# A change to a kernel

A Trainium2 kernel in raw Bass. Each change is traced through the code before it is run; then its result is given, and at the end why.

## The inputs

From the reference program:

~~~python
D_MODEL = 1024
BATCH = 1
SEQ = 512
DEPTH = 2
PLE_DIM = 256
N_EVEN = (DEPTH + 1) // 2
N_ODD = DEPTH // 2
DA_HEADS = 4
DA_HEAD_DIM = 64
DA_V_DIM = 2 * DA_HEAD_DIM
DA_QK_WIDTH = DA_HEADS * 2 * DA_HEAD_DIM
DA_WIDTH = DA_HEADS * DA_V_DIM
HG_HEADS = 4
HG_KDIM = 128
HG_VDIM = 128
HG_KWIDTH = HG_HEADS * HG_KDIM
HG_WIDTH = HG_HEADS * HG_VDIM
HG_CHUNK = 64
DL_HEADS = 16
DL_HEAD_DIM = D_MODEL // DL_HEADS
DL_PAIRS = ((128, 1), (512, 4), (2048, 16))
FFN_DIM = 4 * D_MODEL
ROPE_THETA = 500000.0
ROT_DIM = 64 // 4
ALPHA = (2 * DEPTH) ** 0.25
BETA = (8 * DEPTH) ** -0.25
LN_EPS = 1e-5
Q_BLOCK = 128
DEPTH_2 = 1
GRID_W = 64
N_MEM = 256
EPS = 1e-6
ATT_HEADS = 8
ATT_KV_HEADS = 2
ATT_HEAD_DIM = 64
ATT_WIDTH = ATT_HEADS * ATT_HEAD_DIM
KV_WIDTH = ATT_KV_HEADS * ATT_HEAD_DIM
ROPE_THETA_2 = 10000.0
SGU_GROUPS = 4
SGU_WIDTH = 512
SGU_GROUP_CH = SGU_WIDTH // SGU_GROUPS
SGU_CHUNK = 128
IN_COLS = ATT_WIDTH + 2 * KV_WIDTH + 2 * SGU_WIDTH + 2 * D_MODEL
TOP_K = 2
def setup_inputs(seed=0):
    out = dict(first_inputs(seed))
    for name, value in second_inputs(seed + 1).items():
        if name != "x":
            out[name + "_2"] = value
    return out
def setup_inputs(seed=0):
    import zlib
    import numpy as np
    out = dict(_drawn_inputs(seed))
    spreads = {}
    factors = {'da_lambda': 7.727,
     'da_subln_g': 7.756,
     'hg_lb_logits': 8.0,
     'hg_norm_g': 7.515,
     'ple_norm_g': 3.038,
     'g_q_2': 8.0,
     'g_k_2': 5.934,
     'sgu_ln_b_2': 5.336,
     'g_cross_2': 3.749,
     'g_mem_2': 2.675,
     'b_rg_2': 35.388,
     'b_re_2': 39.403}
    for name, (base, spread) in spreads.items():
        noise = np.random.default_rng([zlib.crc32(name.encode()), seed]).standard_normal(out[name].shape)
        drawn = base * np.exp(spread * noise) if base else spread * noise
        out[name] = __import__('jax').numpy.asarray(drawn.astype(out[name].dtype))
    for name, factor in factors.items():
        out[name] = (out[name] * factor).astype(out[name].dtype)
    return out
~~~

## The kernel

This version passes the check below. Parts that the changes do not touch are left out, as marked.

~~~python
import itertools
import numpy as np
import concourse.bass as bass
from concourse import mybir
from contextlib import ExitStack
F32 = mybir.dt.float32
F32R = mybir.dt.float32r
U32 = mybir.dt.uint32
ACT = mybir.ActivationFunctionType
ALU = mybir.AluOpType
AX = mybir.AxisListType
P = 128
S = 512
NT = S // P
D = 1024
DEPTH = 2
FFN = 4 * D
# ... lines 18 to 20 left out
N_MEM = 256
N_EXPERTS = 16
D_EXPERT = 512
HALF = 512
# ... lines 25 to 31 left out
C_CAUSAL = C_IDENT + P
# ... lines 33 to 84 left out
        self.after = None
        self.release = "bank_free"
        self.set0 = None
        self.banked = False
        self.chunks = [chunk0 + kc * j for j in range(len(srcs))]
class Plan:
    def __init__(self):
        self.groups, self.n_pieces, self.n_banks, self.done, self.freed = [], 0, 0, [], []
        self.before = []
    def place(self, body, trips=1):
        dn, db = sum(len(g.srcs) for g in body), sum(g.banks for g in body)
        first = True
        for _ in range(trips):
# ... lines 98 to 109 left out
            first = False
# ... lines 111 to 122 left out
class Steps:
    def __init__(self, eng, sem):
        self.eng, self.sem, self.n, self.i, self.stride = eng, sem, 0, None, 0
    def mark(self, ins):
        self.n += 1
        ins.then_inc(self.sem, 1)
        return self.n
    def wait(self, n=None):
        self.eng.wait_ge(self.sem, at(self.n if n is None else n, self.stride, self.i))
# ... lines 132 to 139 left out
def bass_two_blocks(nc, t, consts, route_consts, tokens, slot_y, out):
    ctx = ExitStack()
    with ctx:
# ... lines 143 to 145 left out
        def sem(name):
            if name not in sems:
                sems[name] = ctx.enter_context(nc.semaphore(name.replace(".", "_")))
            return sems[name]
# ... lines 150 to 157 left out
        XT, HT = (xt_h, xt_l), (ht_h, ht_l)
# ... lines 159 to 189 left out
        banks = ctx.enter_context(nc.psum_tensor("bank", [P, 8, HALF], F32))
        bank = [banks[:, b, :] for b in range(8)]
# ... lines 192 to 206 left out
        hg_g = small[:, o_hgg:o_hgg + P]
# ... lines 208 to 227 left out
        plan = Plan()
# ... lines 229 to 234 left out
        m0_hf, m0_hq, m0_hi, m0_hg = plan.place([
            Group("hf", pieces(w_in0, 2048), "feat", XT), Group("hq", pieces(w_in0, 1536), "feat", XT),
            tok("hi", w_in0, 2560), tok("hg", w_in0, 3072)])
        m0_q, m0_k, m0_v = plan.place([tok("q0", w_in0, 0), tok("k0", w_in0, 512), tok("v0", w_in0, 1024)])
# ... lines 239 to 242 left out
        HID = 8
        NQ = FFN // (HID * P)
# ... lines 245 to 256 left out
        def tail_groups(layer, w_out, hid0):
            outp = plan.place([tok("out0", w_out, 0), tok("out1", w_out, HALF)])
            wp = t["ple_w_proj"][layer]
            proj = plan.place([tok("proj0", wp, 0, lhs=HT), tok("proj1", wp, HALF, lhs=HT)])
            for g in proj:
                g.release, g.set0, g.banked = "freed_by_act", outp[1].set0, True
            ffn = ffn_groups(layer, hid0)
            wg = t["ple_w_gate"][layer]
            gate = plan.place([tok("gate0", wg, 0), tok("gate1", wg, HALF)])
            return outp, ffn, proj, gate
# ... lines 267 to 271 left out
        tail1 = tail_groups(1, t["od_w_out"][0], NQ * HID)
        tail1[0][0].set0, tail1[0][1].set0 = 0, 4
        for g in tail1[2]:
            g.set0 = tail1[0][1].set0
        m2_q, m2_kv = plan.place([tok("q2", w_in2, 0),
                                  Group("kv2", pieces(w_in2, 512, 256, 4), "tok", XT, kc=4, width=256)])
        m2_sv, m2_su = plan.place([tok("sv", w_in2, 1280), tok("su", w_in2, 768)])
# ... lines 279 to 282 left out
        for g in (m2_sv, m2_su, *m2_gates):
            g.release = "freed_by_act"
        for g in (m2_sv, m2_su, m2_gates[0]):
            g.set0, g.banked = m2_q.set0, True
        SIDE = m2_kv.set0
        ckv = t["w_ckv_2"][0]
        c_k, c_v, c_q = plan.place([Group("ck", pieces(ckv, 0), "feat", HT, toks=N_MEM),
                                    tok("cv", ckv, HALF, lhs=HT, banks=2),
                                    Group("cq", pieces(t["w_cq_2"][0], 0), "feat", XT)])
        c_q.release = c_k.release = "freed_by_act"
        c_k.set0 = c_q.set0 = m2_out[1].set0
# ... lines 294 to 299 stand in the diff
            g = Group(kind, [lambda e, j=j: w[e, j] for j in range(4)], "slot", None, banks=len(banks))
            g.bank = banks
            return g
        def tile_groups():
            return [slot_group("gate", wg, (0,)), slot_group("up", wu, (1,)), slot_group("down", wd, (3, 4))]
# ... lines 305 to 312 left out
        def used(n, i, dn, trips=2):
            name, base = plan.done[n]
            if i is None:
# ... lines 316 to 320 left out
        def freed(g, i):
            if i is None:
                return plan.freed[plan.before[g.g]]
            name, nxt = plan.freed[g.g - 2 + g.dg]
            name2, after = plan.freed[g.g - 2 + 2 * g.dg]
# ... lines 326 to 345 left out
        HI, HG = area(6144, NT, HALF), area(8192, NT, HALF)
# ... lines 347 to 352 left out
        q_stage, k_stage, d_v = (spare[:, 2048 * k:2048 * (k + 1)].rearrange("p (t d) -> p t d", t=NT) for k in range(3))
# ... lines 354 to 362 left out
        XN = area(0, NT, D)
# ... lines 364 to 371 left out
        c_ot, c_probs, c_pt, MEM = area(0, 2, NT, P), area(1024, 3, 2, S), area(8192, 2, 2, S), area(10240, 2, D)
# ... lines 373 to 391 left out
        un = Count()
        for name, k in (("diff", 16), ("dilated", 32), ("gqa", 16), ("cross", 8)):
            un.add(name, k)
        ot = Count()
# ... lines 396 to 410 left out
        diff_steps = [Step(pair(d_qt, d_kt, h, i, (i + 1) * P, h), (i + 1) * P, strip(C_CAUSAL, i),
# ... lines 412 to 420 left out
        cross_steps = [Step([(c_qt[:, h, toks_of(i + c)], c_kt[:, h, :]) for c in range(2)], N_MEM, None,
# ... lines 422 to 471 left out
        def _(sp):
# ... lines 473 to 488 left out
            def tail(groups):
                outp, ffn, proj, gate = groups
# ... lines 491 to 523 left out
            sp.wait_ge(sem("bank_full"), c_v.b + c_v.banks)
# ... lines 525 to 544 left out
        def _(pool):
# ... lines 546 to 561 left out
            def tail(layer, mixer):
                pool.wait_ge(sem("at_out"), un.start[mixer])
# ... lines 564 to 577 left out
            pool.wait_ge(sem("src_ready"), src.start["m2"] + NT)
# ... lines 579 to 581 left out
            pool.wait_ge(sem("ot_lo"), ot.start["cross"])
            load(MEM, t["mem_2"][0].rearrange("(t p) d -> p t d", p=P), "mem_in")
            pool.wait_ge(sem("ot_lo"), ot.start["cross"] + 4)
# ... lines 585 to 607 left out
        def _(act):
# ... lines 609 to 633 left out
            def attention(name, steps, probs, pt, ot_dst=None, extra=None):
                s0, n = un.start[name], len(steps)
                per = n // ot_chunks.get(name, 1)
                def exps(k):
                    w = steps[k]
                    if k >= 4:
                        act.wait_ge(sem("at_out"), s0 + k - 3)
                    if w.mask is None and k >= 3:
                        act.wait_ge(sem("at_trans"), s0 + k - 2)
                    for c in range(2):
                        p = probs[:, k % 3, c, 0:w.keys]
                        act.wait_ge(sem("at_max"), 2 * (s0 + k) + c + 1)
                        nc.scalar.activation(p, p if w.mask is not None else bank[2 * (k % 2) + c][:, 0:w.keys], ACT.Exp,
                                             scale=1.0 if w.mask is None else -1.0, bias=neg_max[:, k % 4, c:c + 1],
                                             accum_out=row_sum[:, k % 4, c:c + 1]).then_inc(sem("at_prob"), 1)
                def copy_pt(k):
                    w = steps[k]
                    act.wait_ge(sem("at_trans"), s0 + k + 1)
                    if k >= 2:
                        act.wait_ge(sem("at_values"), s0 + k - 1)
                    nc.scalar.copy(pt[:, k % 2, :, 0:w.keys], banks[:, T_BANK:T_BANK + 2, 0:w.keys])\
                        .then_inc(sem("at_ptcopy"), 1)
                def out_chunk(hp):
                    act.wait_ge(sem("ot_done"), hp + 1)
                    nc.scalar.copy(ot_dst[0][:, hp, :], bank[O_BANK][:, :]).then_inc(sem("ot_hi"), 1)
                for k in range(n + OT_LAG + 1):
                    if TRANS <= k < n + TRANS:
                        copy_pt(k - TRANS)
                    if k < n:
                        exps(k)
                    if ot_dst is not None and k >= OT_LAG and (k - OT_LAG) % per == per - 1:
                        out_chunk((k - OT_LAG) // per)
                    if extra:
                        extra(k)
            def pairs(name, steps, probs, pt, work):
                s0, n, h0, o0 = un.start[name], len(steps), pair_start[name], ot.start[name]
                def exps(k):
# ... lines 671 to 675 left out
                    for c in range(2):
                        p = probs[:, k % 3, c, 0:w.keys]
                        act.wait_ge(sem("at_max"), 2 * (s0 + k) + c + 1)
                        nc.scalar.activation(p, p if w.mask is not None else bank[2 * (k % 2) + c][:, 0:w.keys], ACT.Exp,
                                             scale=1.0 if w.mask is None else -1.0, bias=neg_max[:, k % 4, c:c + 1],
                                             accum_out=sums[:, k % 8, c:c + 1]).then_inc(sem("at_prob"), 1)
                for k in range(n + OT_LAG):
# ... lines 683 to 691 left out
                    if k >= 7 and k % 4 == 3:
                        hp = (k - 7) // 4
                        act.wait_ge(sem("at_out"), s0 + 4 * hp + 4)
# ... lines 695 to 712 left out
            def square_sums(name, src_v, tiles, waits, junk=JUNK, c=0):
# ... lines 714 to 719 left out
            def tail(layer, groups):
                outp, ffn, proj, gate = groups
# ... lines 722 to 731 left out
                    act.wait_ge(sem("bank_full"), g.b + i + 1)
                    nc.scalar.copy(E_[:, i, k * HALF:(k + 1) * HALF], bank[g.set0 + i][:, :])\
                        .then_inc(sem("freed_by_act"), 1)
# ... lines 735 to 759 left out
                square_sums(f"e{layer}", E_, NT, lambda i: [(sem("freed_by_act"), plan.freed[proj[1].g][1] - 3 + i)], c=8)
# ... lines 761 to 766 left out
                        act.wait_ge(sem("bank_full"), at(g.b + m + 1, g.db, i))
# ... lines 768 to 784 left out
                    act.wait_ge(sem("bank_full"), g.b + i + 1)
# ... lines 786 to 811 left out
                def last_sigmoid(i):
                    sigmoid(1, i)
                    if layer:
                        square_tile("m2", X[:, i, :], i, (sem("x2"), i + 1))
# ... lines 816 to 820 left out
                if layer:
                    square_tile("m2", X[:, 2, :], 2, (sem("x2"), 3))
# ... lines 823 to 841 left out
            for h in range(4):
                act.wait_ge(sem("bank_full"), m0_hf.b + h + 1)
                nc.scalar.activation(SGF[:, h, :], bank[m0_hf.set0 + h][:, :], ACT.Sigmoid).then_inc(sem("freed_by_act"), 1)
            split_for(m0_hq)
            for h in range(4):
                act.wait_ge(sem("bank_full"), m0_hq.b + h + 1)
                nc.scalar.activation(SGQ[:, h, :], bank[m0_hq.set0 + h][:, :], ACT.Sigmoid).then_inc(sem("hg.sq"), 1)
# ... lines 849 to 858 left out
            def take(g, dst):
                for i in range(NT):
                    act.wait_ge(sem("bank_full"), g.b + i + 1)
                    nc.scalar.copy(dst[:, i, :], bank[g.set0 + i][:, :]).then_inc(sem("freed_by_act"), 1)
# ... lines 863 to 865 left out
            for i in range(NT):
                act.wait_ge(sem("bank_full"), m0_hg.b + i + 1)
                nc.scalar.activation(SGG[:, i, :], bank[m0_hg.set0 + i][:, :], ACT.Sigmoid).then_inc(sem("hg.sg"), 1)
# ... lines 869 to 905 left out
                    act.wait_ge(sem("bank_full"), g.b + i + 1)
                    nc.scalar.activation(dst[:, i, :], bank[g.set0 + i][:, :], ACT.Gelu_apprx_tanh)\
                        .then_inc(sem("freed_by_act"), 1)
# ... lines 909 to 912 left out
                    act.wait_ge(sem("bank_full"), g.b + i + 1)
                    nc.scalar.activation(dst[:, i, :], bank[g.set0 + i][:, :], ACT.Sigmoid)\
                        .then_inc(sem("freed_by_act"), 1)
# ... lines 916 to 954 left out
            def cross_square(i):
                square_tile("cross", X[:, i, :], i, (sem("bank_free"), plan.freed[m2_out[1].g][1] - 3 + i))
# ... lines 957 to 960 left out
            hi_tile("cross", 0)
# ... lines 962 to 964 left out
            hi_tile("cross", 1)
# ... lines 966 to 968 left out
            hi_tile("cross", 2)
            split(n + 5, None, 0)
            hi_tile("cross", 3)
# ... lines 972 to 975 left out
                    act.wait_ge(sem("bank_full"), g.b + m + 1)
                    nc.scalar.activation(dst[:, m, :], bank[g.set0 + m][:, 0:n], ACT.Copy, scale=scale)\
                        .then_inc(sem("freed_by_act"), 1)
# ... lines 979 to 989 left out
            for i in range(NT):
                square_tile("moe", X[:, i, :], i, (sem("bank_free"), plan.freed[c_o[1].g][1] - 3 + i), moe_junk[:, :])
# ... lines 992 to 1011 left out
                act.wait_ge(sem("bank_full"), at(g.b + half + 1, g.db, i))
# ... lines 1013 to 1026 left out
                act.wait_ge(sem("bank_full"), at(gate.b + 1, gate.db, i))
# ... lines 1028 to 1059 left out
        def _(dve):
# ... lines 1061 to 1080 left out
                dve.wait_ge(sem("bank_full"), at(g.b + k + 1, g.db, i))
# ... lines 1082 to 1088 left out
            def evacuate(g, dst, cols=slice(0, HALF)):
                for i in range(g.banks):
                    V.tensor_copy(dst[:, i, cols], full(g, i)[:, 0:g.width]).then_inc(sem("bank_free"), 1)
# ... lines 1092 to 1122 left out
            def tile_stats(name, g_k, i):
                dve.wait_ge(sem("bank_free"), plan.freed[g_k][1] - 3 + i)
# ... lines 1125 to 1157 left out
            def rope_heads(g, stage, tmp0, last):
# ... lines 1159 to 1161 left out
                dve.wait_ge(sem("bank_free"), plan.freed[g.g][1])
# ... lines 1163 to 1180 left out
            def attention(name, steps, probs, finish, ot_dst=None, extra=None):
                s0, n = un.start[name], len(steps)
                per = n // ot_chunks.get(name, 1)
                def output(k):
                    dve.wait_ge(sem("at_values"), s0 + k + 1)
                    own.do(V.reciprocal(inv_sum[:, k % 2, :], row_sum[:, k % 4, :]))
                    if ot_dst is not None and k % per == 0 and k // per >= 2:
                        dve.wait_ge(sem("ot_done"), k // per - 1)
                    finish(k, steps[k], inv_sum[:, k % 2, :])
                for k in range(n + OT_LAG + 1):
                    if k < n:
                        row_max(s0, k, steps[k], probs)
                    if VALUES <= k < n + VALUES:
                        output(k - VALUES)
                    if ot_dst is not None and k >= OT_LAG and (k - OT_LAG) % per == per - 1:
                        hp = (k - OT_LAG) // per
                        dve.wait_ge(sem("ot_hi"), ot.start[name] + hp + 1)
                        V.tensor_tensor(ot_dst[1][:, hp, :], bank[O_BANK][:, :],
                                        ot_dst[0][:, hp, :].bitcast(F32), ALU.subtract).then_inc(sem("ot_lo"), 1)
                    if extra:
                        extra(k)
            def pairs(name, steps, probs, work):
                s0, n, h0, o0 = un.start[name], len(steps), pair_start[name], ot.start[name]
                for k in range(n + OT_LAG):
                    if k < n:
                        row_max(s0, k, steps[k], probs)
                    if k % 4 == 0 and k:
                        hp = k // 4 - 1
                        dve.wait_ge(sem("at_prob"), 2 * (s0 + k))
# ... lines 1210 to 1213 left out
                        V.tensor_copy(work[:, 0, :].rearrange("p (s c d) -> p s c d", s=4, c=2),
                                      inv.unsqueeze(3).to_broadcast([P, 4, 2, 64])).then_inc(sem("at_inv"), 1)
                    if k >= 7 and k % 4 == 3:
                        hp = (k - 7) // 4
                        dve.wait_ge(sem("ot_hi"), o0 + hp + 1)
                        V.tensor_tensor(xt_or(name)[1][:, hp, :], work[:, 2, :], xt_or(name)[0][:, hp, :].bitcast(F32),
                                        ALU.subtract).then_inc(sem("ot_lo"), 1)
                    if k >= 6 and k % 4 == 2:
# ... lines 1222 to 1225 left out
                        V.tensor_tensor(work[:, 2, :], bank[V_BANK][:, :], work[:, 1, :], ALU.mult)\
                            .then_inc(sem("at_out"), 4)
# ... lines 1228 to 1231 left out
            def scaled(k, w, inv):
                V.tensor_tensor(w.out.rearrange("p (c d) -> p c d", c=2),
                                bank[V_BANK][:, 0:2 * w.dv].rearrange("p (c d) -> p c d", c=2),
                                inv.unsqueeze(2).to_broadcast([P, 2, w.dv]), ALU.mult).then_inc(sem("at_out"), 1)
            def difference(k, w, inv):
                own.mark(V.tensor_tensor(inv[:, 1:2], inv[:, 1:2], nlam, ALU.mult))
                own.do(V.tensor_scalar(w.out, bank[V_BANK][:, 0:P], inv[:, 0:1], None, ALU.mult))
                V.scalar_tensor_tensor(w.out, bank[V_BANK][:, P:2 * P], inv[:, 1:2], w.out, ALU.mult, ALU.add)\
                    .then_inc(sem("at_out"), 1)
                dve.wait_ge(sem("at_out"), un.start["diff"] + k + 1)
                square_sum(w.out, 16 + 4 * (k % NT) + k // NT)
            def tail(layer, groups):
                outp, ffn, proj, gate = groups
                ln1, ln2 = f"ln1_{layer}", f"ln2_{layer}"
                def residual(k, i):
                    g, cols = outp[k], slice(k * HALF, (k + 1) * HALF)
                    V.scalar_tensor_tensor(Y[:, i, cols], X[:, i, cols], ALPHA, full(g, i)[:, :], ALU.mult, ALU.add)\
                        .then_inc(sem("bank_free"), 1)
# ... lines 1250 to 1260 left out
                dve.wait_ge(sem("bank_free"), plan.freed[outp[0].g][1])
# ... lines 1262 to 1295 left out
                def add_to_y(k, m, i):
                    y = Y[:, m, k * HALF:(k + 1) * HALF]
                    V.tensor_tensor(y, full(ffn[2 + k], m, i)[:, :], y, ALU.add).then_inc(sem("bank_free"), 1)
# ... lines 1299 to 1311 left out
                dve.wait_ge(sem("bank_free"), plan.freed[last - 1][1])
# ... lines 1313 to 1332 left out
                def gated_e(k, i):
# ... lines 1334 to 1336 left out
                    V.tensor_tensor(TMP[:, i, :], TMP[:, i, :], E_[:, i, cols], ALU.mult).then_inc(sem("bank_free"), 1)
                    dve.wait_ge(sem("bank_free"), plan.freed[g.g][1] - 3 + i)
# ... lines 1339 to 1362 left out
                    tile_rms("m2", X[:, i, :], XN[:, i, :], GAIN[0], i)
                dve.wait_ge(sem("gain_a"), gain_a["m2"])
# ... lines 1365 to 1368 left out
                lo_tile("m2", 0)
# ... lines 1370 to 1374 left out
                lo_tile("m2", 1)
                gated_e(1, 3)
                lo_tile("m2", 2)
                norm(3)
                lo_tile("m2", 3)
# ... lines 1380 to 1407 left out
                dve.wait_ge(sem("freed_by_act"), h + 1)
# ... lines 1409 to 1413 left out
            for h in range(4):
                dve.wait_ge(sem("hg.sq"), h + 1)
                V.tensor_tensor(HQ[:, h, :], full(m0_hq, h)[:, :], SGQ[:, h, :], ALU.mult).then_inc(sem("bank_free"), 1)
            dve.wait_ge(sem("bank_free"), plan.freed[m0_hq.g][1])
# ... lines 1418 to 1429 left out
            def decays(h):
                b = by_chunk(SGF[:, h, :])
                own.mark(V.tensor_tensor(by_chunk(DMID), b, b[:, :, 31:32].to_broadcast(chunks), ALU.subtract))
                V.tensor_tensor(by_chunk(DEND), b[:, :, 63:64].to_broadcast(chunks), b, ALU.subtract)\
                    .then_inc(sem("hg.d"), 1)
            def operands(h):
# ... lines 1436 to 1440 left out
                own.mark(V.tensor_tensor(by_pair(QA, 0), by_pair(HQ[:, h, :], 0), by_pair(EB, 0), ALU.mult))
                own.mark(V.tensor_tensor(by_pair(QB, 1), by_pair(HQ[:, h, :], 1), by_pair(EB, 1), ALU.mult))
            def masked(h):
                dve.wait_ge(sem("hg.a"), h + 1)
                pair = cst[:, C_PAIR:C_PAIR + P].bitcast(U32).unsqueeze(1).to_broadcast([P, NT, P])
                own.mark(V.copy_predicated(AM.rearrange("p (t s) -> p t s", s=P), pair,
# ... lines 1447 to 1463 left out
            def rope(g, stage):
                dve.wait_ge(sem("freed_by_act"), plan.freed[g.g][1])
                v = stage.rearrange("p t (g d) -> p t g d", d=64)
                x1, x2 = v[:, :, :, 0:8], v[:, :, :, 8:16]
                temps = [side[:, 256 * k:256 * (k + 1)].rearrange("p (t g d) -> p t g d", t=NT, d=8) for k in range(4)]
                rotate(x1, x2, cos1.unsqueeze(2), sin1.unsqueeze(2), [P, NT, 8, 8], temps, [x1], [x2], None)
                tell(sem("roped"))
            decays(0)
            split_for(m0_hi)
            operands(0)
            split(m0_hg.n + LOOK, None, 0)
            for h, g in enumerate((m0_hg, m0_q, m0_k, m0_v)):
# ... lines 1476 to 1495 stand in the diff
                        dve.wait_ge(sem("hg.sg"), i + 1)
                        V.tensor_tensor(HG[:, i, :], full(m0_hg, i)[:, :], SGG[:, i, :], ALU.mult).then_inc(sem("bank_free"), 1)
            head_out(3)
            own.wait()
            dve.sem_inc(sem("hg.read"), 1)
            dve.sem_inc(sem("hg.stat"), 1)
            def hgrn_norm(k):
# ... lines 1503 to 1505 left out
                if 2 <= k < 6:
                    i = k - 2
                    for h in range(4):
                        hv = slice(h * P, (h + 1) * P)
                        ins = V.scalar_tensor_tensor(HI[:, i, hv], HI[:, i, hv], rs[:, 4 * i + h:4 * i + h + 1],
                                                     HG[:, i, hv], ALU.mult, ALU.mult)
# ... lines 1512 to 1517 left out
            attention("diff", diff_steps, d_probs, difference, extra=hgrn_norm)
# ... lines 1519 to 1522 left out
            for i in range(NT):
                for h in range(4):
                    hv, col = slice(h * P, (h + 1) * P), 16 + 4 * i + h
                    ins = V.scalar_tensor_tensor(d_o[:, i, hv], d_o[:, i, hv], rs[:, col:col + 1], sub_g, ALU.mult, ALU.mult)
# ... lines 1527 to 1539 left out
            dve.wait_ge(sem("bank_free"), plan.freed[m2_q.g][1])
# ... lines 1541 to 1553 left out
            for i in range(NT):
                ps = full(m2_kv, i)
                own.mark(V.tensor_copy(kst[:, i, :], ps[:, 0:P]))
                V.tensor_copy(g_v[:, i, :], ps[:, P:2 * P]).then_inc(sem("bank_free"), 1)
# ... lines 1558 to 1569 left out
            dve.wait_ge(sem("freed_by_act"), plan.freed[m2_sv.g][1])
# ... lines 1571 to 1581 left out
            V.tensor_tensor(SV, SV, sgu_b.unsqueeze(1).to_broadcast(over_tiles), ALU.add).then_inc(sem("sgu.vn"), 1)
            split(m2_gates[0].n + 1, None, 0)
            split(m2_gates[0].n + 2, None, 0)
            for i in range(NT):
                dve.wait_ge(sem("sgu_mm"), i + 1)
                dve.wait_ge(sem("freed_by_act"), plan.freed[m2_su.g][1] - 3 + i)
                for g in range(4):
                    cols = slice(g * P, (g + 1) * P)
                    ins = V.scalar_tensor_tensor(SU[:, i, cols], bank[SIDE + i][:, cols], b_s[:, g:g + 1], SU[:, i, cols],
# ... lines 1591 to 1602 left out
            for k, g in enumerate(m2_att):
                split_for(g)
                dve.wait_ge(sem("freed_by_act"), plan.freed[m2_gates[3].g][1])
                for i in range(NT):
                    V.tensor_tensor(GA[k][:, i, :], full(g, i)[:, :], GA[k][:, i, :], ALU.mult)\
                        .then_inc(sem("bank_free"), 1)
            split_for(m2_sgu[0])
            for i in range(NT):
                V.tensor_tensor(GB[:, i, 0:HALF], full(m2_sgu[0], i)[:, :], GB[:, i, 0:HALF], ALU.mult)\
                    .then_inc(sem("bank_free"), 1)
            dve.wait_ge(sem("bank_free"), plan.freed[m2_sgu[0].g][1])
            for i in range(NT):
                V.tensor_tensor(GA[0][:, i, :], GA[0][:, i, :], GB[:, i, 0:HALF], ALU.add)
            def merge(i):
                V.tensor_tensor(GB[:, i, HALF:D], full(m2_sgu[1], i)[:, :], GB[:, i, HALF:D], ALU.mult)\
                    .then_inc(sem("bank_free"), 1)
                dve.wait_ge(sem("bank_free"), plan.freed[m2_sgu[1].g][1] - 3 + i)
# ... lines 1620 to 1636 left out
            def add_to_x(g, k, i):
                cols = slice(k * HALF, (k + 1) * HALF)
                V.tensor_tensor(X[:, i, cols], full(g, i)[:, :], X[:, i, cols], ALU.add).then_inc(sem("bank_free"), 1)
# ... lines 1640 to 1644 left out
                tile_rms("cross", X[:, i, :], XN[:, i, :], GAIN[1], i)
# ... lines 1646 to 1652 left out
            lo_tile("cross", 0)
# ... lines 1654 to 1658 left out
            lo_tile("cross", 1)
            cross_norm(3)
            split(n + 4, None, 0)
            lo_tile("cross", 2)
            split(n + 5, None, 0)
            lo_tile("cross", 3)
# ... lines 1665 to 1697 left out
            V.tensor_tensor(logits, bank[LOGITS][:, 0:80].rearrange("p (t g) -> p t g", g=20),
                            r_bias.unsqueeze(1).to_broadcast([P, NT, 20]), ALU.add).then_inc(sem("rt_read"), 1)
            dve.wait_ge(sem("rt_read"), 1)
            wide = [P, NT, 4]
            def best(v, m, shifted, key, one_hot, signal=None):
                own.do(V.tensor_reduce(m, v, AX.X, ALU.max))
                ins = V.tensor_tensor(shifted, v, m.unsqueeze(2).to_broadcast(wide), ALU.subtract)
# ... lines 1705 to 1774 left out
            for k in range(2):
                js = slice(NT * k, NT * k + NT)
# ... lines 1777 to 1806 left out
                dve.wait_ge(sem("bank_full"), at(up.b + 1, up.db, i))
# ... lines 1808 to 1816 left out
            with dve.Fori(0, PAIRS) as i:
# ... lines 1818 to 1835 left out
                                       ALU.mult, ALU.add).then_inc(sem("final_x"), 1)
                if i:
                    normalised(i - 1)
            normalised(NT - 1)
# ... lines 1840 to 1846 stand in the diff
                js, ms_ = js or range(len(g.srcs)), range(g.banks)
# ... lines 1848 to 1854 stand in the diff
                            name, free = freed(g, i)
                            pe.wait_ge(sem(name), free)
                    if m == 0:
                        pe.wait_ge(sem("w_lo"), at(n + 1, g.dn, i))
                    wh = w_h[:, n % SLOTS, :].rearrange("p (c n) -> p c n", c=g.kc)
                    wl = w_l[:, n % SLOTS, :].rearrange("p (c n) -> p c n", c=g.kc)
                    if g.after in seam:
# ... lines 1862 to 1865 left out
                        elif j == 0 or chunk // 4 != (chunk - g.kc) // 4:
                            pe.wait_ge(sem("tr_lo"), tr.start[g.after] + 2 * m + chunk // 4 + 1)
                    elif g.after == "x":
                        if m == 0 and j in (0, 2):
                            pe.wait_ge(sem("tr_lo"), tr.start["x"] + (7 if j == 0 else 8))
                    elif g.after and (j == 0 or m == 0):
# ... lines 1872 to 1874 left out
                    for kk in range(g.kc):
# ... lines 1876 to 1879 left out
                        for p, (a, b) in enumerate(((hi_op, wh), (hi_op, wl), (lo_op, wh))):
                            first, last = j == kk == p == 0, j == last_piece and kk == g.kc - 1 and p == 2
                            if g.form == "tok":
                                mm = T.matmul(bank[set0 + m][:, 0:g.width], a[:, c, toks_of(m)], b[:, kk, :],
                                              start=first, stop=last)
                            else:
                                mm = T.matmul(bank[set0 + m][:, 0:g.toks], b[:, kk, m * P:(m + 1) * P],
                                              a[:, c, 0:g.toks], start=first, stop=last)
                    if j == last_piece:
                        mm.then_inc(sem("bank_full"), 1)
                    elif m == g.banks - 1:
# ... lines 1891 to 1893 left out
            def transpose_tile(name, src_tile, i):
                v = seam[name]
                pe.wait_ge(sem("src_ready"), src.start[name] + i + 1)
                if i < 2:
                    k = max(k for k in range(v.k) if plan.groups[k].set0 == v.first[0])
                    pe.wait_ge(sem(plan.freed[k][0]), plan.freed[k][1])
                elif v.own_banks:
                    pe.wait_ge(sem(plan.freed[v.k][0]), plan.freed[v.k][1] - (2 if i == 2 else 0))
# ... lines 1902 to 1907 left out
            def seam_tile(name, v, i):
                return lambda: transpose_tile(name, tiles_of(v), i)
            def all_free(g):
                for k in (g - 1, g):
                    pe.wait_ge(sem(plan.freed[k][0]), plan.freed[k][1])
            def transpose(name, src_tile, tiles=NT, waits=()):
                chunks = tr_chunks.get(name, 8)
                for i in range(tiles):
                    for s_, v_ in waits[i]:
                        pe.wait_ge(s_, v_)
                    for c in range(chunks):
                        mm = T.transpose(tr_bank(name, c)[:, toks_of(i)], src_tile(i, c), ident)
                        if i == tiles - 1:
# ... lines 1921 to 1923 left out
            def src_waits(name, tiles=NT):
                return [[(sem("src_ready"), src.start[name] + i + 1)] for i in range(tiles)]
# ... lines 1926 to 1937 left out
            def scores(s0, k, w):
                for c, (q, key) in enumerate(w.scores):
                    if k >= 2:
                        pe.wait_ge(sem("at_prob" if w.mask is None else "at_max"), 2 * (s0 + k - 2) + c + 1)
                    T.matmul(bank[2 * (k % 2) + c][:, 0:w.keys], q, key, start=True, stop=True)\
                        .then_inc(sem("at_scores"), 1)
            def trans(s0, k, w, probs):
                if k >= 1:
                    pe.wait_ge(sem("at_ptcopy"), s0 + k)
                for c in range(2):
                    pe.wait_ge(sem("at_prob"), 2 * (s0 + k) + c + 1)
# ... lines 1949 to 1955 stand in the diff
                    w = steps[k]
                    pe.wait_ge(sem("at_ptcopy"), s0 + k + 1)
                    if k >= 1:
                        pe.wait_ge(sem("at_out"), s0 + k)
                    for c in range(2):
                        for b, v in enumerate(w.values[c]):
                            mm = T.matmul(bank[V_BANK][:, c * w.dv:(c + 1) * w.dv], pt[:, k % 2, c, toks_of(b)], v,
                                          start=b == 0, stop=b == len(w.values[c]) - 1)
                    mm.then_inc(sem("at_values"), 1)
                for k in range(n + OT_LAG + 1):
                    if k < n:
                        scores(s0, k, steps[k])
                    if TRANS <= k < n + TRANS:
                        trans(s0, k - TRANS, steps[k - TRANS], probs)
                    if VALUES <= k < n + VALUES:
                        values(k - VALUES)
                    if ot_src is not None and k >= OT_LAG and (k - OT_LAG) % per == per - 1:
                        hp = (k - OT_LAG) // per
                        pe.wait_ge(sem("at_out"), s0 + per * (hp + 1))
                        if hp >= 1:
                            pe.wait_ge(sem("ot_lo"), ot.start[name] + hp)
                        for i in range(NT):
                            mm = T.transpose(bank[O_BANK][:, toks_of(i)], ot_src[:, hp % 2, i, :], ident)
# ... lines 1979 to 1985 stand in the diff
                s0, n, h0 = un.start[name], len(steps), pair_start[name]
                for k in range(n + VALUES):
                    if k < n:
                        scores(s0, k, steps[k])
                    if TRANS <= k < n + TRANS:
                        t_ = k - TRANS
                        trans(s0, t_, steps[t_], probs)
                    if k >= VALUES:
                        v_, w = k - VALUES, steps[k - VALUES]
                        pe.wait_ge(sem("at_ptcopy"), s0 + v_ + 1)
                        if v_ % 4 == 0 and v_:
                            pe.wait_ge(sem("at_out"), s0 + v_)
                        for b in range(w.keys // P):
                            for c in range(2):
                                mm = T.matmul(bank[V_BANK][rows_of(c), toks_of(v_ % 4)], w.values[c][b],
                                              pt[:, v_ % 2, c, toks_of(b)], start=b == 0, stop=b == w.keys // P - 1)
                        mm.then_inc(sem("at_values"), 1)
                    if k % 4 == 1 and k >= 5:
                        hp = (k - 5) // 4
                        pe.wait_ge(sem("at_inv"), h0 + hp + 1)
                        if hp:
                            pe.wait_ge(sem("at_out"), s0 + 4 * hp)
                        for i in range(4):
                            mm = T.transpose(bank[B_BANK][:, toks_of(i)], work[:, 0, toks_of(i)], ident)
                        mm.then_inc(sem("at_spread"), 1)
                    if k == n:
# ... lines 2012 to 2025 stand in the diff
                    product(outp[0], js=(1, 2))
                transpose(f"p{layer}", tiles_of(PTOK), waits=[[(sem("p_in"), 16 * (layer + 1))]] * NT)
                if layer:
                    pe.wait_ge(sem("ot_lo"), ot.start["dilated"] + ot_chunks["dilated"])
                product(outp[0], js=(3,))
                pe.wait_ge(sem("tr_lo"), tr.start[f"p{layer}"] + 2)
                ln1, ln2 = f"ln1_{layer}", f"ln2_{layer}"
                nxt, v = ("m2", XN) if layer else ("x1", X)
# ... lines 2034 to 2041 stand in the diff
                    product(g, NQ - 1)
                product(ffn[3], NQ - 1, tiles=True, then={(2, 1): seam_tile(ln2, X, 0), (3, 1): seam_tile(ln2, X, 1)})
                product(gate[0], tiles=True, then={(0, 2): seam_tile(ln2, X, 2), (1, 3): seam_tile(ln2, X, 3)})
                product(gate[1], tiles=True, then={(2, 1): seam_tile(nxt, v, 0), (3, 1): seam_tile(nxt, v, 1)})
# ... lines 2046 to 2056 left out
            for g in (m0_hf, m0_hq, m0_hi):
                product(g)
            def hgrn_scores(h):
                if h == 0:
                    pe.wait_ge(sem("bank_free"), plan.freed[m0_hq.g][1])
# ... lines 2062 to 2069 left out
            def hgrn_states(h):
                pe.wait_ge(sem("freed_by_act"), plan.freed[m0_hi.g][1])
# ... lines 2072 to 2087 left out
            for h, g in enumerate((m0_hg, m0_q, m0_k, m0_v)):
                product(g, then={(1, 1): lambda h=h: hgrn_scores(h), (1, 2): lambda h=h: hgrn_states(h),
                                 (1, 3): lambda h=h: hgrn_out(h)})
            all_free(m0_v.g)
            query_chunks("q0", tiles_of(q_stage), 4)
            pe.wait_ge(sem("hg.read"), 1)
            query_chunks("k0", tiles_of(k_stage), 4)
# ... lines 2095 to 2105 left out
            attention("diff", diff_steps, d_probs, d_pt, extra=hgrn_transposed)
            tail(0, tail0)
            seq = (*m1_qk, *m1_v)
            product(seq[0], tiles=True, then={(0, 1): seam_tile("x1", X, 2), (1, 1): seam_tile("x1", X, 3)})
            for k, g in enumerate(seq):
                if 1 <= k <= 4:
                    product(g, then={(2, 2): lambda k=k: query_chunks(f"qk{k - 1}", tiles_of(l_stage), 4)})
                    copied(f"qk{k - 1}", 4)
                elif k:
                    product(g)
# ... lines 2116 to 2122 stand in the diff
                query_chunks("q2", tiles_of(g_stage), 4)
            def keys_transposed():
                copied("q2", 4)
                query_chunks("kv2", lambda i, c: k_dup[:, i, 2 * c:2 * c + 2, :], 2)
# ... lines 2127 to 2135 left out
                    for g in range(4):
                        mm = T.matmul(bank[SIDE + i][:, toks_of(g)], ws_t[:, g, :], SV[:, i, toks_of(g)],
                                      start=True, stop=True)
                    mm.then_inc(sem("sgu_mm"), 1)
# ... lines 2140 to 2146 stand in the diff
            pe.wait_ge(sem("tr_lo"), tr.start["sgu"] + 4)
            pairs("gqa", gqa_steps, g_probs, g_pt, g_work, 0, m2_gates[1])
            product(m2_gates[1], js=(1, 2, 3))
            pe.wait_ge(sem("ot_lo"), ot.start["gqa"] + ot_chunks["gqa"])
            def merged_tile(i):
                return lambda: transpose_tile("merged", lambda i, c: GA[c // 4][:, i, toks_of(c % 4)], i)
            for g in (*m2_gates[2:], *m2_att, m2_sgu[0]):
                product(g)
            product(m2_sgu[1], tiles=True, then={(m + 1, 1): merged_tile(m) for m in range(3)})
# ... lines 2156 to 2164 left out
            product(m2_out[0], tiles=True, then={(0, 1): merged_tile(3), (2, 3): memory_transposed})
            pe.wait_ge(sem("tr_lo"), tr.start["mem"] + 4)
            product(m2_out[1], tiles=True, then={(2, 1): seam_tile("cross", XN, 0), (3, 1): seam_tile("cross", XN, 1)})
            product(c_k, then={(3, 0): seam_tile("cross", XN, 2), (3, 2): seam_tile("cross", XN, 3)})
            pe.wait_ge(sem("tr_lo"), tr.start["cross"] + 6)
# ... lines 2170 to 2177 stand in the diff
                pe.wait_ge(sem("tr_lo"), tr.start["moe"] + i + 1)
                for c in range(8):
                    mm = T.matmul(bank[LOGITS][:, 20 * i:20 * i + 20], RT[:, c, toks_of(i)], rt_raw[:, c, :],
                                  start=c == 0, stop=c == 7)
# ... lines 2182 to 2189 left out
            all_free(c_o[1].g)
# ... lines 2191 to 2230 left out
                    mm.then_inc(sem("bank_full" if j == 3 else "piece_used"), 1)
# ... lines 2232 to 2263 left out
                            mm.then_inc(sem("bank_full"), 1)
# ... lines 2265 to 2306 left out
~~~

## The check

Each version is built for the chip and then run in the instruction-level simulator with its race detector on. The run must end, and the outputs must be finite and agree with the reference within bounds. A version can fail by a data race, a semaphore race, a deadlock, NaN or inf, wrong values, a read of memory that it has not written, or a refusal by the build. The simulator fills memory that was never written with NaN and refuses most reads of bytes that still belong to an earlier tile.

## Change 1, to the kernel above

~~~diff
--- before.py
+++ after.py
@@ -294,6 +294,7 @@
         c_v.set0 = 4 - c_k.set0
         c_k.banked = True
         c_o = plan.place([tok(f"co{c}", t["w_co_2"][0], c * HALF) for c in range(2)])
+        c_o[0].set0, c_o[1].set0 = 0, 4
         wg, wu = (t[name][0].rearrange("e (j p c) n -> e j p (c n)", p=P, c=2) for name in ("w_gate_2", "w_up_2"))
         wd = t["w_down_2"][0].rearrange("e (j p) n -> e j p n", p=P)
         def slot_group(kind, w, banks):
@@ -1476,20 +1477,19 @@
                 if h:
                     split(g.n + LOOK, None, 0)
                     head_out(h - 1)
-                    decays(h)
-                    if h == 1:
-                        heads_g = HG.rearrange("p t (h d) -> p (t h) d", d=P)
-                        dve.wait_ge(sem("bank_free"), plan.freed[m0_hg.g][1])
-                        own.mark(V.tensor_tensor(heads_g, heads_g, hg_g.unsqueeze(1).to_broadcast([P, 16, P]), ALU.mult))
-                    elif h == 2:
-                        rope(m0_q, q_stage)
-                    else:
-                        rope(m0_k, k_stage)
                     operands(h)
                 split(g.n + LOOK + 1, None, 0)
+                if h == 1:
+                    heads_g = HG.rearrange("p t (h d) -> p (t h) d", d=P)
+                    dve.wait_ge(sem("bank_free"), plan.freed[m0_hg.g][1])
+                    own.mark(V.tensor_tensor(heads_g, heads_g, hg_g.unsqueeze(1).to_broadcast([P, 16, P]), ALU.mult))
+                elif h:
+                    rope(*((m0_q, q_stage) if h == 2 else (m0_k, k_stage)))
                 masked(h)
                 split(g.n + LOOK + 2, None, 0)
                 states(h)
+                if h < 3:
+                    decays(h + 1)
                 split(g.n + LOOK + 3, None, 0)
                 if h == 0:
                     for i in range(NT):
@@ -1840,7 +1840,7 @@
         @block.tensor
         def _(pe):
             T = nc.tensor
-            def product(g, i=None, js=None, tiles=False, then=None):
+            def product(g, i=None, js=None, tiles=False, then=None, freed_at=None):
                 set0 = g.set0
                 hi_op, lo_op = g.lhs
                 last_piece = len(g.srcs) - 1
@@ -1848,7 +1848,9 @@
                 for m, j in [(m, j) for m in ms_ for j in js] if tiles else [(m, j) for j in js for m in ms_]:
                     n = g.n + j
                     if j == 0 and plan.before[g.g] is not None:
-                        if (tiles or g.banked) and i is None:
+                        if freed_at:
+                            pe.wait_ge(sem(freed_at[0]), freed_at[1] - 3 + m)
+                        elif (tiles or g.banked) and i is None:
                             name, free = freed(g, i)
                             pe.wait_ge(sem(name), free - (plan.groups[plan.before[g.g]].banks - 1 - m))
                         elif m == 0:
@@ -1949,7 +1951,7 @@
                     for b in range(w.keys // P):
                         mm = T.transpose(bank[T_BANK + c][:, toks_of(b)], probs[:, k % 3, c, toks_of(b)], ident)
                 mm.then_inc(sem("at_trans"), 1)
-            def attention(name, steps, probs, pt, ot_src=None, extra=None):
+            def attention(name, steps, probs, pt, ot_src=None, extra=None, follower=None):
                 s0, n = un.start[name], len(steps)
                 per = n // ot_chunks.get(name, 1)
                 def values(k):
@@ -1979,7 +1981,10 @@
                         mm.then_inc(sem("ot_done"), 1)
                     if extra:
                         extra(k)
-                pe.wait_ge(sem("at_out"), s0 + n)
+                    if follower and k == n:
+                        pe.wait_ge(sem("at_prob"), 2 * (s0 + n))
+                        pe.wait_ge(sem("ot_lo"), ot.start[name] + 2)
+                        product(follower, js=(0,))
                 if ot_src is not None:
                     pe.wait_ge(sem("ot_lo"), ot.start[name] + ot_chunks[name])
             def pairs(name, steps, probs, pt, work, chunks, follower):
@@ -2012,14 +2017,15 @@
                         pe.wait_ge(sem("at_prob" if steps[0].mask is None else "at_max"), 2 * (s0 + n))
                         pe.wait_ge(sem("ot_lo"), ot.start[name] + chunks)
                         product(follower, js=(0,))
-                pe.wait_ge(sem("at_out"), s0 + n)
             def tail(layer, groups):
                 outp, ffn, proj, gate = groups
                 if layer == 0:
                     def heads_transposed():
                         transpose("mix0a", tiles_of(d_o), waits=src_waits("mix0a"))
                     pe.wait_ge(sem("tr_lo"), tr.start["mix0b"] + 4)
-                    product(outp[0], js=(0, 1), then={(1, 1): heads_transposed})
+                    product(outp[0], js=(0, 1), then={
+                        (1, 0): lambda: pe.wait_ge(sem("at_out"), un.start["diff"] + len(diff_steps)),
+                        (1, 1): heads_transposed})
                     pe.wait_ge(sem("tr_lo"), tr.start["mix0a"] + 4)
                     product(outp[0], js=(2,))
                 else:
@@ -2034,8 +2040,11 @@
                 product(outp[1], tiles=True, then={(2, 1): seam_tile(ln1, X, 0), (3, 1): seam_tile(ln1, X, 1)})
                 product(proj[0], then={(0, 0): seam_tile(ln1, X, 2)})
                 product(proj[1], then={(0, 0): seam_tile(ln1, X, 3)})
-                all_free(proj[1].g)
-                with pe.Fori(0, NQ - 1) as i:
+                product(ffn[0], 0, freed_at=plan.freed[proj[1].g] if ffn[0].set0 == proj[1].set0 else None)
+                product(ffn[1], 0, freed_at=plan.freed[proj[1].g])
+                product(ffn[2], 0)
+                product(ffn[3], 0)
+                with pe.Fori(1, NQ - 1) as i:
                     for g in ffn:
                         product(g, i)
                 for g in ffn[:3]:
@@ -2116,7 +2125,7 @@
             all_free(seq[-1].g)
             pairs("dilated", dilated_steps, l_probs, l_pt, l_work, 6, tail1[0][0])
             tail(1, tail1)
-            product(m2_q, tiles=True, then={(0, 1): seam_tile("m2", XN, 2), (1, 2): seam_tile("m2", XN, 3)})
+            product(m2_q, tiles=True, then={(0, 1): seam_tile("m2", XN, 2), (1, 3): seam_tile("m2", XN, 3)})
             product(m2_kv)
             def queries_transposed():
                 pe.wait_ge(sem("bank_free"), plan.freed[m2_kv.g][1])
@@ -2140,7 +2149,7 @@
             def sgu_transposed():
                 pe.wait_ge(sem("src_ready"), src.start["sgu"] + NT)
                 transpose("sgu", tiles_of(SU), waits=[[]] * NT)
-            product(m2_sv, then={(2, 2): queries_transposed})
+            product(m2_sv, then={(0, 3): queries_transposed})
             product(m2_su, then={(1, 1): keys_transposed, (0, 3): sgu_product})
             product(m2_gates[0], then={(3, 1): sgu_transposed})
             all_free(m2_gates[0].g)
@@ -2170,8 +2179,8 @@
             product(c_v)
             product(c_q)
             all_free(c_q.g)
-            attention("cross", cross_steps, c_probs, c_pt, c_ot)
-            product(c_o[0])
+            attention("cross", cross_steps, c_probs, c_pt, c_ot, follower=c_o[0])
+            product(c_o[0], js=(1,))
             product(c_o[1], tiles=True, then={(2, 1): seam_tile("moe", xn, 0), (3, 1): seam_tile("moe", xn, 1)})
             def route(i):
                 pe.wait_ge(sem("tr_hi"), tr.start["moe"] + i + 1)
~~~

### Trace

1. Hunks in order.
- `c_o[0].set0, c_o[1].set0 = 0, 4`: PSUM banks 0-3 and 4-7 for the two cross output groups.
- DVE hgrn loop: `decays(h)` becomes `decays(h + 1)` after `states(h)`; the HG gain and both `rope` calls move below `operands(h)`. Touches DMID, DEND, HG, q_stage, k_stage, `side`, `hg.d`, `own`, `roped`.
- `product` gains `freed_at`: one wait per bank at j == 0.
- PE `attention` gains `follower` at k == n and loses its closing `at_out` wait; `pairs` loses the same wait.
- `tail(0)`: an `at_out` wait at key (1, 0) of `outp[0]`.
- `tail`: `all_free(proj[1].g)` removed, trip 0 of ffn unrolled, `Fori(1, NQ - 1)`.
- m2_q key (1,2) to (1,3); m2_sv key (2,2) to (0,3).
- Cross: follower `c_o[0]`, then `js=(1,)`.

2. What is a `then` key? `{(m + 1, 1): merged_tile(m) for m in range(3)}` on a tiled product reads as (bank m, piece j). `m2_su` with (1,1) then (0,3) agrees: piece 1, bank 1, then piece 3, bank 0. The dispatch line itself is left out.

3. Cross follower: can PE reach its waits at k = 8? n = 8, and `out_chunk` runs when (k - OT_LAG) is odd, since per = 8 // 4 = 2. `pairs` on ACT must reach k = n + 3 for its last `k % 4 == 3`, so OT_LAG is taken as 4 (its definition is left out). Chunk 0 falls at k = 5 and chunk 1 at k = 7. At k = 7 PE issues its transposes (`ot_done` 2), ACT copies (`ot_hi` 2), DVE subtracts (`ot_lo` 2). PE's wait `ot.start + 2` at k = 8 needs only k = 7 work. `at_prob` 2*(s0+8) needs `exps(7)`, which ACT runs at k = 7 after `at_out` s0+4 and `at_trans` s0+5, both produced earlier. No cycle.

4. Does the follower overwrite live banks? Scores use `bank[2 * (k % 2) + c]`, banks 0-3. The last readers are row_max and the Exp; the Exp waits `at_max`, and PE waits `at_prob` 2*(s0+n). With set0 = 0 the matmuls land exactly there, while chunks 2 and 3 use the T, V and O banks. The operand is XT chunks 0-1 for piece 0, two chunks a piece: `ot_lo` + 2 covers it. Piece 1 follows the closing `ot_lo` + 4. Accumulation: `start` comes at j == 0 and the `js=(1,)` call continues the same banks with nothing else issued into them between; the bits of other banks' first matmuls stay apart, since the Trainium skill's PSUM page limits the clear to the bank written.

5. Does the weight split for `c_o[0]` arrive before DVE is blocked by PE? PE at k = 8 needs `w_lo` for c_o[0].n. If DVE split that piece only after its attention loop, PE and DVE would wait on each other. The lines around the call are left out; the visible calls `split(g.n + LOOK, ...)` during product g run LOOK pieces ahead, so the splits for c_q reach into c_o[0]. That points to no deadlock, though not from a printed line.

6. Removed `at_out` in `attention`. Cross: chunk 3 waits `s0 + per * (hp + 1)` = s0 + 8 on PE itself, so the V bank is free before `c_o[1]` writes banks 4-7. Its O bank is covered by `ot_lo` + 4, the T banks by `at_ptcopy` in `values`. Diff has no ot_src: `outp[0]` piece 0 writes bank set0+0, set0+1, then key (1,0) waits `at_out`, before set0+2. Score banks are read before `at_prob`, which `trans` waits for, and T banks before `at_ptcopy`. If set0 is 4, banks 4 and 5 would be T banks and bank 6 V; the new wait stands exactly between. If set0 is 0, nothing live is touched. Either placement closes.

7. Removed `at_out` in `pairs`. gqa: the follower's banks were already opened at k == n; the remaining pieces go into the same banks, then `ot_lo` is awaited in full. Dilated: `outp[0]` pieces 1 and 2 stay in banks 0-3 (set0 = 0). Next is `transpose("p1")`, waiting only for `p_in`, ahead of the `ot_lo` wait. Does `tr_bank("p1", c)` meet V_BANK or B_BANK, still being read for the last pair? Its definition is left out. With the T banks it is safe, as `at_ptcopy` s0+n was awaited by the last `values` step. With V or B it would need an order after the last pair's reads. This is the open point.

8. ffn trip 0. `proj` groups share outp[1]'s set and release `freed_by_act` four times each. `freed_at` waits count-3+m for m = 0..3: bank m's own copy, cumulative, so proj[0] is included. The group on that set gets it: ffn[1] always, ffn[0] when the sets match. In the other case ffn[0] sits on outp[0]'s set, whose residual reads precede the ln1 values that PE transposes, and ffn[0] consumes. ffn[2] and ffn[3] with i = 0 use `freed(g, 0)`, the value the loop expression gave on its first trip. `Fori(1, 3)` runs trips 1 and 2, and `NQ - 1` = 3 remains peeled. Four trips in all, so counts agree.

9. hgrn. Calls: decays(0), operands(0), then per h: masked, states, decays(h+1) for h = 0..2; operands(h) at the head of h = 1..3. Each head gets one decays before its operands, and `hg.d` still steps once each. Can `decays(1)` overwrite DMID or DEND while ACT reads head 0's? `operands(0)` consumes QD and KD, made from DMID, and the DEND exponential; it comes earlier in DVE order, though its waits are left out. `rope` moves later: `freed_by_act` of m0_q is more easily met, and nothing PE needs before `query_chunks` follows from it. HG gain at h = 1 still follows the h = 0 writes, with its `bank_free` wait kept.

10. Seam keys. m2_q has pieces 0-3; tile 3 is transposed at (1,3), before tile 3 is multiplied. `queries_transposed` moves from piece 2, bank 2 to piece 3, bank 0. PE now needs the split of m2_sv piece 3 before the q2 transposes; DVE would have to produce it without first awaiting them. The lines are left out, and lookahead splitting speaks for it. `copied("q2", 4)` still comes later, in m2_su.

11. Weighing. No printed line breaks. Remaining doubts, in order: the p1 transposes after the dropped wait (a possible race), then split lookahead for c_o[0] and m2_sv (a hang). The riskiest new access is the follower writing banks 0-3 inside the cross loop, closed by `pe.wait_ge(sem("at_prob"), 2 * (s0 + n))`. The forecast is a pass, with moderate confidence.

Verdict before the run: it passes the check (chance of passing: 73 in 100).

### Result

The version passed the check. It also gave the right result on a Trainium2 chip.

## Why change 1 passed

A near version failed with a data race:

~~~text
PsumBankConflict: PSUM bank conflict (core 0): PE WRITE(bank) and the earlier Activation READ(bank) both use PSUM bank 5, partitions 0-31, and nothing orders them: the earlier instruction is Activation instruction #569 and engine PE is only synchronized with Activation instructions through #568.
Prior Instruction I-2661 : ACT TensorCopy wait:S[bank_full]>=154 out=[dt.float32@arena_set+5632:[[17408, 128], [1, 512]]] in=[dt.float32@bank_set+2560:[[4096, 128], [1, 512]]]  update:S[freed_by_act]++1
[cut]
~~~

From that version to this one:

~~~diff
--- before.py
+++ after.py
@@ -1841,5 +1841,5 @@
         def _(pe):
             T = nc.tensor
-            def product(g, i=None, js=None, tiles=False, then=None, first=None):
+            def product(g, i=None, js=None, tiles=False, then=None, freed_at=None):
                 set0 = g.set0
                 hi_op, lo_op = g.lhs
@@ -1849,6 +1849,6 @@
                     n = g.n + j
                     if j == 0 and plan.before[g.g] is not None:
-                        if first:
-                            pe.wait_ge(sem(first[0]), first[1] - 3 + m)
+                        if freed_at:
+                            pe.wait_ge(sem(freed_at[0]), freed_at[1] - 3 + m)
                         elif (tiles or g.banked) and i is None:
                             name, free = freed(g, i)
@@ -2041,7 +2041,8 @@
                 product(proj[0], then={(0, 0): seam_tile(ln1, X, 2)})
                 product(proj[1], then={(0, 0): seam_tile(ln1, X, 3)})
-                product(ffn[0], 0, first=plan.freed[proj[1].g])
-                for g in ffn[1:]:
-                    product(g, 0)
+                product(ffn[0], 0, freed_at=plan.freed[proj[1].g] if ffn[0].set0 == proj[1].set0 else None)
+                product(ffn[1], 0, freed_at=plan.freed[proj[1].g])
+                product(ffn[2], 0)
+                product(ffn[3], 0)
                 with pe.Fori(1, NQ - 1) as i:
                     for g in ffn:
~~~

The place most easily broken is trip 0 of `ffn`, which now starts writing a PSUM set while ACT may still be copying `proj[1]` out of it. What keeps it right is `pe.wait_ge(sem(freed_at[0]), freed_at[1] - 3 + m)`: bank m is written only after ACT's copy of bank m.

The near version had the same arithmetic, but its parameter was called `first`. Further down in the same loop, `product` assigns `first, last = j == kk == p == 0, ...`. After bank m = 0 the name therefore holds False. With i = 0, the `i is None` branch fails and `elif m == 0` fails too, so banks 1 to 3 are written with no wait for their release.

The message fits. Bank 5 is set 4 plus m = 1. PE is synchronized with ACT only through #568, while #569 reads bank 5. The PE writer is not named; it is likely `ffn[0]`. The near version gave `ffn[1]` no such wait, but four intact waits in `ffn[0]`, which PE issues first, would have ordered `ffn[1]` too, so the lost waits are the fault with either writer. The name `freed_at` is not reassigned in the printed lines of `product`, so each bank waits. `ffn[0]` takes that wait when its set equals `proj[1]`'s, and `ffn[1]` always does.

The deciding rule comes from the code (Python rebinding) and the message. The Trainium skill's PSUM page independently makes two engines on one bank and quadrant at the same time an error.

The trace in hindsight. Step 8 decided the case: it recounted the waits as "count-3+m for m = 0..3" and matched them to ACT's four copies of `proj[1]`. It did not ask whether the parameter survives the loop, which is where the near version broke, and step 11 ranked the cross follower as riskier.

The passing run settles, for the simulator, step 7's open doubt about the `p1` transposes and the split lookahead doubts of steps 5 and 10. The chip run gave the right result but does not by itself prove order.

Steps 5, 7 and 10 rested on left-out lines. Step 3 inferred OT_LAG = 4 and took four cross chunks, neither of them printed. Step 9's "made from DMID" is likewise not printed.

To carry over. When a helper gains a parameter that guards a wait inside a loop, check that no later line of the loop body reassigns that name, then count the wait for the second bank as well as the first.
